# Order of the four HGRN projection GEMMs in each head group, with the weight plan reordered to match

A Trainium2 kernel in Tile, reviewed for correctness before it was run.

## The reference

~~~python
import math
import jax, jax.numpy as jnp
from jax import lax
import numpy as np
D_MODEL = 2048
BATCH = 1
SEQ = 256
DEPTH = 1
CHUNK = 64
Q_BLOCK = 128
N_MEM = 256
HG_HEADS = 16
HG_KDIM = 128
HG_VDIM = D_MODEL // HG_HEADS
HG_K = HG_HEADS * HG_KDIM
HG_V = HG_HEADS * HG_VDIM
MLA_HEADS = 16
Q_LORA = 512
KV_LORA = 512
QK_NOPE = 128
QK_ROPE = 64
V_HEAD = 128
MLA_QK = QK_NOPE + QK_ROPE
MLA_V = MLA_HEADS * V_HEAD
ROPE_THETA = 10000.0
XA_HEADS = 4
XA_HEAD_DIM = 128
XA_WIDTH = XA_HEADS * XA_HEAD_DIM
D_FF = 5632
FFN_RESIDUAL_WEIGHT = 0.5
EPS = 1e-6
IN_SPLITS = (HG_K, HG_K, HG_V, HG_V, Q_LORA, KV_LORA, QK_ROPE, D_MODEL, D_MODEL)
IN_DIM = HG_K + HG_K + HG_V + HG_V + Q_LORA + KV_LORA + QK_ROPE + D_MODEL + D_MODEL
kernel_name = 'hybrid_hgrn2_mla_macaron_sandwich_memory_block'
def rms_norm(x, g):
    xf = x.astype(jnp.float32)
    y = xf * lax.rsqrt(jnp.mean(xf * xf, axis=-1, keepdims=True) + EPS)
    return (y * g.astype(jnp.float32)).astype(x.dtype)
def rotary(x, cos, sin):
    x1, x2 = jnp.split(x, 2, axis=-1)
    return jnp.concatenate([x1 * cos - x2 * sin, x2 * cos + x1 * sin], axis=-1)
def split_columns(u):
    parts, start = [], 0
    for width in IN_SPLITS:
        parts.append(u[..., start:start + width])
        start += width
    return parts
def swiglu_half_step(x, pre_g, w_gate, w_up, w_down, post_g):
    h = rms_norm(x, pre_g)
    y = (jax.nn.silu(h @ w_gate) * (h @ w_up)) @ w_down
    return x + FFN_RESIDUAL_WEIGHT * rms_norm(y, post_g)
def hgrn2_chunk_scan(q, k, log_f, v):
    B, S, H, K = q.shape
    V = v.shape[-1]
    n = S // CHUNK
    def to_chunks(t):
        return t.reshape(B, n, CHUNK, H, t.shape[-1]).transpose(1, 0, 3, 2, 4)
    causal = jnp.tril(jnp.ones((CHUNK, CHUNK), dtype=bool))
    def step(state, inp):
        qc, kc, gc, vc = inp
        b = jnp.cumsum(gc, axis=2)
        diff = b[:, :, :, None, :] - b[:, :, None, :, :]
        decay = jnp.exp(jnp.where(causal[None, None, :, :, None], diff, -jnp.inf))
        scores = jnp.einsum('bhtk,bhsk,bhtsk->bhts', qc, kc, decay)
        o = (jnp.einsum('bhts,bhsv->bhtv', scores, vc)
             + jnp.einsum('bhtk,bhkv->bhtv', qc * jnp.exp(b), state))
        b_last = b[:, :, -1:, :]
        new_state = (jnp.exp(b_last[:, :, 0, :])[..., None] * state
                     + jnp.einsum('bhsk,bhsv->bhkv', kc * jnp.exp(b_last - b), vc))
        return new_state, o
    state0 = jnp.zeros((B, H, K, V), jnp.float32)
    _, o = lax.scan(step, state0, (to_chunks(q), to_chunks(k), to_chunks(log_f), to_chunks(v)))
    return o.transpose(1, 0, 3, 2, 4).reshape(B, S, H, V)
def chunk_causal_attention(q, k, v, scale):
    B, S, H, Dqk = q.shape
    Dv = v.shape[-1]
    nblk = S // Q_BLOCK
    qb = q.reshape(B, nblk, Q_BLOCK, H, Dqk).transpose(1, 0, 2, 3, 4)
    key_chunk = jnp.arange(S) // CHUNK
    def one_block(args):
        blk, q_blk = args
        query_chunk = (blk * Q_BLOCK + jnp.arange(Q_BLOCK)) // CHUNK
        mask = key_chunk[None, :] <= query_chunk[:, None]
        s = jnp.einsum('bqhd,bkhd->bhqk', q_blk, k, preferred_element_type=jnp.float32) * scale
        s = jnp.where(mask[None, None], s, -jnp.inf)
        p = jax.nn.softmax(s, axis=-1).astype(v.dtype)
        return jnp.einsum('bhqk,bkhd->bqhd', p, v)
    out = lax.map(one_block, (jnp.arange(nblk), qb))
    return out.transpose(1, 0, 2, 3, 4).reshape(B, S, H, Dv)
def hybrid_mixer(x, cos, sin, lb, pre_g, w_in, hg_norm_g, q_norm_g, w_q_up, kv_norm_g,
                 w_kv_up, w_branch_a, w_branch_b, w_out, post_g):
    B, S, _ = x.shape
    f32 = jnp.float32
    h = rms_norm(x, pre_g)
    u = h @ w_in
    q_hg, f_hg, i_hg, og_hg, c_q, c_kv, k_pe, gate_a, gate_b = split_columns(u)
    f_raw = f_hg.astype(f32).reshape(B, S, HG_HEADS, HG_KDIM)
    lb_h = lb.reshape(HG_HEADS, HG_KDIM)
    log_f = jnp.logaddexp(jnp.log(lb_h), jnp.log1p(-lb_h) + jax.nn.log_sigmoid(f_raw))
    k_in = (1.0 - lb_h) * jax.nn.sigmoid(-f_raw)
    q_in = jax.nn.silu(q_hg.astype(f32)).reshape(B, S, HG_HEADS, HG_KDIM)
    v_in = i_hg.astype(f32).reshape(B, S, HG_HEADS, HG_VDIM)
    o_a = hgrn2_chunk_scan(q_in, k_in, log_f, v_in).astype(x.dtype)
    o_a = (rms_norm(o_a, hg_norm_g.reshape(HG_HEADS, HG_VDIM))
           * jax.nn.silu(og_hg).reshape(B, S, HG_HEADS, HG_VDIM))
    y_a = o_a.reshape(B, S, HG_V) @ w_branch_a
    q = (rms_norm(c_q, q_norm_g) @ w_q_up).reshape(B, S, MLA_HEADS, MLA_QK)
    q_nope, q_pe = q[..., :QK_NOPE], q[..., QK_NOPE:]
    q_pe = rotary(q_pe, cos[:, :, None, :], sin[:, :, None, :])
    kv = (rms_norm(c_kv, kv_norm_g) @ w_kv_up).reshape(B, S, MLA_HEADS, QK_NOPE + V_HEAD)
    k_nope, v = kv[..., :QK_NOPE], kv[..., QK_NOPE:]
    k_pe = rotary(k_pe, cos, sin)
    q_full = jnp.concatenate([q_nope, q_pe], axis=-1)
    k_full = jnp.concatenate(
        [k_nope, jnp.broadcast_to(k_pe[:, :, None, :], (B, S, MLA_HEADS, QK_ROPE))], axis=-1)
    o_b = chunk_causal_attention(q_full, k_full, v, MLA_QK ** -0.5)
    y_b = o_b.reshape(B, S, MLA_V) @ w_branch_b
    y = jax.nn.sigmoid(gate_a) * y_a + jax.nn.sigmoid(gate_b) * y_b
    return x + rms_norm(y @ w_out, post_g)
def memory_cross_attention(x, mem, pre_g, mem_g, w_q, w_k, w_v, w_o, post_g):
    B, S, _ = x.shape
    M = mem.shape[1]
    h = rms_norm(x, pre_g)
    m = rms_norm(mem, mem_g)
    q = (h @ w_q).reshape(B, S, XA_HEADS, XA_HEAD_DIM)
    k = (m @ w_k).reshape(B, M, XA_HEADS, XA_HEAD_DIM)
    v = (m @ w_v).reshape(B, M, XA_HEADS, XA_HEAD_DIM)
    s = jnp.einsum('bqhd,bkhd->bhqk', q, k, preferred_element_type=jnp.float32) * XA_HEAD_DIM ** -0.5
    p = jax.nn.softmax(s, axis=-1).astype(v.dtype)
    o = jnp.einsum('bhqk,bkhd->bqhd', p, v).reshape(B, S, XA_WIDTH)
    return x + rms_norm(o @ w_o, post_g)
def setup_inputs(seed: int = 0) -> dict:
    key = jax.random.key(seed)
    ks = iter(jax.random.split(key, 40))
    L = DEPTH
    def w(shape, fan_in):
        return jax.random.normal(next(ks), shape, jnp.float32) * fan_in ** -0.5
    def gain(n):
        return 1.0 + 0.02 * jax.random.normal(next(ks), (L, n), jnp.float32)
    x = jax.random.normal(next(ks), (BATCH, SEQ, D_MODEL), jnp.float32)
    mem = jax.random.normal(next(ks), (BATCH, N_MEM, D_MODEL), jnp.float32)
    offset = jax.random.randint(next(ks), (BATCH, 1), 0, 64, dtype=jnp.int32) * CHUNK
    positions = (offset + jnp.arange(SEQ, dtype=jnp.int32)[None, :]).astype(jnp.int32)
    hgrn_lb_logits = 0.5 * jax.random.normal(next(ks), (L + 1, HG_K), jnp.float32)
    return {
        'x': x, 'mem': mem, 'positions': positions, 'hgrn_lb_logits': hgrn_lb_logits,
        'ffn1_pre_g': gain(D_MODEL),
        'ffn1_w_gate': w((L, D_MODEL, D_FF), D_MODEL),
        'ffn1_w_up': w((L, D_MODEL, D_FF), D_MODEL),
        'ffn1_w_down': w((L, D_FF, D_MODEL), D_FF),
        'ffn1_post_g': gain(D_MODEL),
        'mix_pre_g': gain(D_MODEL),
        'w_in': w((L, D_MODEL, IN_DIM), D_MODEL),
        'hg_norm_g': gain(HG_V),
        'mla_q_norm_g': gain(Q_LORA),
        'mla_w_q_up': w((L, Q_LORA, MLA_HEADS * MLA_QK), Q_LORA),
        'mla_kv_norm_g': gain(KV_LORA),
        'mla_w_kv_up': w((L, KV_LORA, MLA_HEADS * (QK_NOPE + V_HEAD)), KV_LORA),
        'w_branch_a': w((L, HG_V, D_MODEL), HG_V),
        'w_branch_b': w((L, MLA_V, D_MODEL), MLA_V),
        'w_out': w((L, D_MODEL, D_MODEL), D_MODEL),
        'mix_post_g': gain(D_MODEL),
        'xa_pre_g': gain(D_MODEL),
        'xa_mem_g': gain(D_MODEL),
        'xa_w_q': w((L, D_MODEL, XA_WIDTH), D_MODEL),
        'xa_w_k': w((L, D_MODEL, XA_WIDTH), D_MODEL),
        'xa_w_v': w((L, D_MODEL, XA_WIDTH), D_MODEL),
        'xa_w_o': w((L, XA_WIDTH, D_MODEL), XA_WIDTH),
        'xa_post_g': gain(D_MODEL),
        'ffn2_pre_g': gain(D_MODEL),
        'ffn2_w_gate': w((L, D_MODEL, D_FF), D_MODEL),
        'ffn2_w_up': w((L, D_MODEL, D_FF), D_MODEL),
        'ffn2_w_down': w((L, D_FF, D_MODEL), D_FF),
        'ffn2_post_g': gain(D_MODEL),
    }
def reference(x, mem, positions, hgrn_lb_logits,
              ffn1_pre_g, ffn1_w_gate, ffn1_w_up, ffn1_w_down, ffn1_post_g,
              mix_pre_g, w_in, hg_norm_g, mla_q_norm_g, mla_w_q_up, mla_kv_norm_g, mla_w_kv_up,
              w_branch_a, w_branch_b, w_out, mix_post_g,
              xa_pre_g, xa_mem_g, xa_w_q, xa_w_k, xa_w_v, xa_w_o, xa_post_g,
              ffn2_pre_g, ffn2_w_gate, ffn2_w_up, ffn2_w_down, ffn2_post_g):
    f32 = jnp.float32
    inv_freq = 1.0 / (ROPE_THETA ** (jnp.arange(0, QK_ROPE, 2, dtype=f32) / QK_ROPE))
    ang = positions.astype(f32)[..., None] * inv_freq
    cos = jnp.cos(ang).astype(x.dtype)
    sin = jnp.sin(ang).astype(x.dtype)
    lower_bounds = jnp.cumsum(jax.nn.softmax(hgrn_lb_logits.astype(f32), axis=0), axis=0)
    for l in range(DEPTH):
        x = swiglu_half_step(x, ffn1_pre_g[l], ffn1_w_gate[l], ffn1_w_up[l], ffn1_w_down[l], ffn1_post_g[l])
        x = hybrid_mixer(x, cos, sin, lower_bounds[l], mix_pre_g[l], w_in[l], hg_norm_g[l],
                         mla_q_norm_g[l], mla_w_q_up[l], mla_kv_norm_g[l], mla_w_kv_up[l],
                         w_branch_a[l], w_branch_b[l], w_out[l], mix_post_g[l])
        x = memory_cross_attention(x, mem, xa_pre_g[l], xa_mem_g[l], xa_w_q[l], xa_w_k[l],
                                   xa_w_v[l], xa_w_o[l], xa_post_g[l])
        x = swiglu_half_step(x, ffn2_pre_g[l], ffn2_w_gate[l], ffn2_w_up[l], ffn2_w_down[l], ffn2_post_g[l])
    return x
_drawn_inputs = setup_inputs
def setup_inputs(seed=0):
    import zlib
    import numpy as np
    out = dict(_drawn_inputs(seed))
    spreads = {}
    factors = {'ffn1_pre_g': 3.415,
     'ffn1_post_g': 4.918,
     'hg_norm_g': 12.54,
     'mla_q_norm_g': 8.0,
     'mla_kv_norm_g': 8.0,
     'mix_post_g': 4.222,
     'xa_pre_g': 5.15,
     'xa_mem_g': 3.366,
     'xa_post_g': 18.374,
     'ffn2_pre_g': 29.726,
     'ffn2_post_g': 46.777}
    for name, (base, spread) in spreads.items():
        noise = np.random.default_rng([zlib.crc32(name.encode()), seed]).standard_normal(out[name].shape)
        drawn = base * np.exp(spread * noise) if base else spread * noise
        out[name] = __import__('jax').numpy.asarray(drawn.astype(out[name].dtype))
    for name, factor in factors.items():
        out[name] = (out[name] * factor).astype(out[name].dtype)
    return out
~~~

## The kernel before

This version passed the check below.

Parts that the change does not touch are left out, as marked.

~~~python
import math
from contextlib import ExitStack
import concourse.bass as bass
import concourse.tile as tile
from concourse import mybir
from concourse._compat import with_exitstack
from concourse.masks import make_identity
F32 = mybir.dt.float32
F32R = mybir.dt.float32r
BF16 = mybir.dt.bfloat16
I32 = mybir.dt.int32
U8 = mybir.dt.uint8
AF = mybir.ActivationFunctionType
ALU = mybir.AluOpType
AX = mybir.AxisListType
P = 128
D = 2048
T = 256
KC = D // P
DFF = 5632
EPS = 1e-6
NBLK = DFF // 256
SEG = ((0, 12), (12, 22))
NEG = -1.0e30
SKEW = 2
HOLD = 1
TAIL = 5
WARM = 12
GCOL = {"ffn1": 0, "mix": 16, "xa": 32, "mem": 48, "ffn2": 64, "qn": 80, "kvn": 84, "hg": 88, "lb0": 104, "lb1": 120}
NGC = 136
GROW = {"ffn1": 0, "mix": 1, "xa": 2, "ffn2": 3}
class Layer:
    def __init__(self, ctx, tc, A):
        self.tc, self.nc, self.A = tc, tc.nc, A
        nc = self.nc
        ep = lambda name, bufs, **k: ctx.enter_context(tc.tile_pool(name=name, bufs=bufs, **k))
# ... lines 37 to 55 left out
        self.ident = self.cst.tile([P, P], F32, name="ident")
        make_identity(nc, self.ident)
        self.gc = self.cst.tile([P, NGC], F32, name="gc")
# ... lines 59 to 62 left out
    SLOTS = {"A": 8, "B": 6, "G": 4, "C": 5}
    def slot(self, tag, s="s", dt=F32):
        return self.sl.tile([P, 1024], dt, name=self.nm(s), tag=tag, bufs=self.SLOTS[tag])
    def tmp(self, s="t", dt=F32):
        return self.t2.tile([P, 512], dt, name=self.nm(s), tag="t")
    def sm(self, n, s="m"):
        return self.small.tile([P, n], F32, name=self.nm(s), tag=f"sm{n}", bufs=8)
    def bank(self, s="pm"):
        return self.pm.tile([P, 512], F32, name=self.nm(s), tag="m")
    def feed(self, ahead):
        nc = self.nc
        while self.ready < min(self.at + ahead, len(self.plan)):
# ... lines 75 to 77 left out
            raw = self.wraw.tile([P, n], F32, name=self.nm("raw"), tag="raw")
# ... lines 79 to 81 left out
            else:
                hi = self.wsp.tile([P, n], F32R, name=self.nm("whi"), tag="whi")
                lo = self.wsp.tile([P, n], F32R, name=self.nm("wlo"), tag="wlo")
# ... lines 85 to 87 left out
            self.ready += 1
    def weights(self, behind=False):
        with self.tc.high_priority(), self.tc.issue_after(self.last_lo.ins) if behind else ExitStack():
            self.feed(1)
        self.at += 1
        return self.q.pop(0)
    def gemm(self, act, k0, k1, name="g", head=0, tail=0, warm=0):
        nc = self.nc
        ps = [self.pg.tile([P, 512], F32, name=self.nm(name), tag="g") for _ in range(2)]
# ... lines 97 to 100 left out
        for grp in groups:
# ... lines 102 to 109 left out
            for k, m in order:
                wh, wl = w[(k - ks[0]) // 2]
                c = slice(512 * ((k - k0) % 2), 512 * ((k - k0) % 2) + 512)
                ah, al = act(k, m)
                nc.tensor.matmul(ps[m], lhsT=ah, rhs=wh[:, c], start=(k == k0), stop=False)
                nc.tensor.matmul(ps[m], lhsT=ah, rhs=wl[:, c], start=False, stop=False)
                self.last_mm = nc.tensor.matmul(ps[m], lhsT=al, rhs=wh[:, c], start=False, stop=(k == k1 - 1))
        self.settle()
        return ps
# ... lines 119 to 148 left out
    def gain_split(self, hi, lo, pieces):
        nc = self.nc
        for o, ps, g in pieces:
            ins = nc.scalar.activation(hi[:, o], ps, AF.Identity, scale=self.gc[:, g : g + 1])
        for o, ps, g in pieces:
            self.last_lo = nc.vector.scalar_tensor_tensor(lo[:, o], ps, self.gc[:, g : g + 1], hi[:, o].bitcast(F32), ALU.mult, ALU.subtract)
        return ins
    def turn(self, h, hi, lo):
# ... lines 157 to 161 left out
        def strips(x):
            for q in range(4):
                nc.scalar.activation(ov[32 * q : 32 * q + 32, :, :, x, :], bv[32 * x : 32 * x + 32, :, :, q, :], AF.Copy)
        self.defer([lambda x=x: strips(x) for x in range(4)] + [lambda: self.part_split(hi, lo, o)])
    def defer(self, jobs):
        self.later += [(self.at + 3, f) for f in jobs]
    def turn_heads(self, ps, r, func, name, swap):
        nc = self.nc
        o = self.slot("A", name)
# ... lines 171 to 175 left out
        for m in range(2):
            a, b = self.tmp("ta"), self.tmp("tb")
            nc.scalar.activation(a, ps[m], func, scale=r[m])
            nc.vector.transpose(b, a)
            self.defer([lambda b=b, m=(1 - m if swap else m), x=x: strips(b, m, x) for x in range(4)])
        return o
    def block_T(self, hi, lo, x, gcols=None, scale=None):
# ... lines 183 to 198 left out
    def sumsq(self, ss_col, src, scale=1.0):
        junk = self.jk.tile([P, 512], BF16, name=self.nm("sq"), tag="jk")
        self.nc.scalar.activation(junk[:, : src.shape[-1]], src, AF.Square, scale=scale, accum_out=ss_col)
    def step(self, xs, which, ys=None, post=None):
        nc = self.nc
        hi = [self.hp.tile([P, 1024], F32R, name=self.nm("hh"), tag="hh") for _ in range(4)]
        lo = [self.hp.tile([P, 1024], F32R, name=self.nm("hl"), tag="hl") for _ in range(4)]
# ... lines 206 to 230 left out
        def factors():
# ... lines 232 to 235 left out
            r.extend(self.rstd_tile(ss, m, D) for m in range(2))
        self.pending = [lambda j=j: block(j) for j in range(1, 4)] + [factors]
        return hi, lo, r
    def settle(self, n=4):
# ... lines 240 to 242 left out
    def load_gain(self, which, j):
        g = self.gb.tile([P, 512], F32, name=self.nm("gb"), tag="gb")
        self.nc.gpsimd.dma_start(out=g, in_=self.A["grow"][GROW[which] : GROW[which] + 1, 512 * j : 512 * j + 512].to_broadcast([P, 512]))
        return g
    def postnorm_block(self, j, m, g, y, src, ss, weight):
        self.sumsq(ss[:, m * 4 + j : m * 4 + j + 1], src)
        gain = lambda: self.nc.vector.scalar_tensor_tensor(y, src, weight, g, ALU.mult, ALU.mult)
        if j < 3:
            return gain()
        return self.rstd_tile(ss, m, D), gain
    def ffn(self, st, which, aside=None):
        nc = self.nc
        act, r = self.halves(st[0], st[1]), st[2]
        ys = [None] * 4
        ss, ry = self.sm(8, "ssy"), []
        for si, (b0, b1) in enumerate(SEG):
            quads = []
            for b in range(b0, b1):
                ps = self.gemm(act, 0, KC, "gu", head=SKEW if b == 0 else 0, warm=WARM if b == 0 else 0)
                if (b - b0) % 2 == 0:
                    tag = "A" if len(quads) < 4 else "B"
# ... lines 264 to 276 left out
            for j in range(4):
                ps = self.gemm(fa, 0, 2 * (b1 - b0), "dn", tail=TAIL if si == 1 and j == 3 else 0)
                if si == 0:
                    ys[j] = self.slot("G", "y")
# ... lines 281 to 289 left out
    def plan_ffn(self, which):
        gu, dn = self.A[which + "_gu"], self.A[which + "_dn"]
        for b0, b1 in SEG:
            self.plan += [gu[b, t] for b in range(b0, b1) for t in range(KC // 2)]
            self.plan += [dn[j, t] for j in range(4) for t in range(b0, b1)]
        n = len(self.plan)
        self.spare.update({n - 1 - i: "C" if i < 2 else "B" for i in range(4)})
    def load_x(self):
        xs = []
        for j in range(4):
            x = self.xp.tile([P, 1024], F32, name=self.nm("x"), tag="x")
# ... lines 301 to 316 left out
    def gemm_T(self, act, nk, name="gt"):
        nc = self.nc
        ps = [self.pg.tile([P, 512], F32, name=self.nm(name), tag="g") for _ in range(2)]
        for k in range(nk):
            if k % 2 == 0:
                wh, wl = self.weights()
            ah, al = act(k)
            for f in range(4):
                c = slice(512 * (k % 2) + f * P, 512 * (k % 2) + f * P + P)
                o = ps[f // 2][:, (f % 2) * 256 : (f % 2) * 256 + 256]
                first, last = k == 0 and f % 2 == 0, k == nk - 1 and f % 2 == 1
                nc.tensor.matmul(o, lhsT=wh[:, c], rhs=ah, start=first, stop=False)
                nc.tensor.matmul(o, lhsT=wh[:, c], rhs=al, start=False, stop=False)
                nc.tensor.matmul(o, lhsT=wl[:, c], rhs=ah, start=False, stop=last)
        return ps
    @staticmethod
    def whole(hi, lo):
        return lambda k: (hi[k // 4][:, (k % 4) * 256 : (k % 4) * 256 + 256], lo[k // 4][:, (k % 4) * 256 : (k % 4) * 256 + 256])
    @staticmethod
    def halves(hi, lo):
        return lambda k, m: (
            hi[k // 4][:, (k % 4) * 256 + m * P : (k % 4) * 256 + m * P + P],
            lo[k // 4][:, (k % 4) * 256 + m * P : (k % 4) * 256 + m * P + P],
        )
    def mixer_consts(self):
        nc, v, c = self.nc, self.nc.vector, self.cst
        self.lmask = c.tile([P, 12 * 64], U8, name="lmask")
# ... lines 344 to 347 left out
        self.cut = c.tile([P, 256], F32, name="cut")
# ... lines 349 to 351 left out
        self.amask = c.tile([P, 384], F32, name="amask")
# ... lines 353 to 357 left out
        self.la, self.lc = c.tile([P, 16], F32, name="la"), c.tile([P, 16], F32, name="lc")
        m, e0, e1 = (c.tile([P, 16], F32, name=n) for n in ("lbm", "lbe0", "lbe1"))
# ... lines 360 to 368 left out
        self.lca = c.tile([P, 16], F32, name="lca")
        v.tensor_tensor(self.lca, self.lc, self.la, ALU.subtract)
        pi = c.tile([P, 2], I32, name="posi")
        nc.gpsimd.dma_start(out=pi, in_=self.A["pos"])
        pf = c.tile([P, 2], F32, name="posf")
        v.tensor_copy(pf, pi)
        fr = c.tile([P, 32], F32, name="freq")
# ... lines 376 to 407 left out
        self.sin2, self.cos2 = c.tile([P, 2, 64], F32, name="sin2"), c.tile([P, 2, 64], F32, name="cos2")
# ... lines 409 to 428 left out
    def latent(self, ps, r, gkey):
        nc = self.nc
        c, ss = self.slot("C", "c"), self.sm(2, "ss")
        for m in range(2):
            nc.scalar.activation(c[:, m * 512 : m * 512 + 512], ps[m], AF.Identity, scale=r[m])
            self.sumsq(ss[:, m : m + 1], ps[m], scale=r[m])
        r2 = self.rstd(ss, 2, 512)
# ... lines 436 to 440 left out
    def key_pe(self, act, r):
        nc = self.nc
        ps = self.bank("kpe")
        wh, wl = self.weights()
        for k in range(KC):
            ah, al = act(k)
            c = slice(64 * k, 64 * k + 64)
            nc.tensor.matmul(ps[:64, :256], lhsT=wh[:, c], rhs=ah, start=(k == 0), stop=False)
            nc.tensor.matmul(ps[:64, :256], lhsT=wh[:, c], rhs=al, start=False, stop=False)
            nc.tensor.matmul(ps[:64, :256], lhsT=wl[:, c], rhs=ah, start=False, stop=(k == KC - 1))
        kt = self.tmp("kt")
        nc.vector.tensor_copy(kt[:64, :256], ps[:64, :256])
        pk = self.bank("pk")
        for m in range(2):
            nc.tensor.transpose(pk[:, m * 64 : m * 64 + 64], kt[:64, m * P : m * P + P], self.ident[:64, :64])
        kr = self.tmp("kr")
        k2 = self.tmp("k2")
        for m in range(2):
            nc.scalar.activation(kr[:, m * 64 : m * 64 + 64], pk[:, m * 64 : m * 64 + 64], AF.Identity, scale=r[m])
            for h in range(2):
                o = k2[:, m * P + h * 64 : m * P + h * 64 + 64].rearrange("p (h d) -> p h d", h=1)
                self.rotary(o, kr[:, m * 64 : m * 64 + 64].rearrange("p (h d) -> p h d", h=1), m, 1)
        pt = self.bank("pT")
        for m in range(2):
            nc.tensor.transpose(pt[:, m * P : m * P + P], k2[:, m * P : m * P + P], self.ident)
        self.kpeT = self.cst.tile([P, 512], F32, name="kpeT")
        nc.gpsimd.memset(self.kpeT, 0.0)
        for h in range(2):
            nc.vector.tensor_copy(self.kpeT[64 * h : 64 * h + 64, 256 * h : 256 * h + 256], pt[64 * h : 64 * h + 64, :256])
    def query_pe(self, ps):
        nc = self.nc
        out = self.slot("B", "qpeT")
        rot = [self.tmp("qr") for _ in range(2)]
        for m in range(2):
            self.rotary(rot[m].rearrange("p (h d) -> p h d", d=64), ps[m].rearrange("p (h d) -> p h d", d=64), m, 8)
        for half in range(2):
            pt = self.bank("pT")
            for c in range(2):
                for m in range(2):
                    nc.tensor.transpose(pt[:, c * 256 + m * P : c * 256 + m * P + P], rot[m][:, (2 * half + c) * P : (2 * half + c + 1) * P], self.ident)
            nc.scalar.activation(out[:, 512 * half : 512 * half + 512], pt, AF.Copy)
        return out
    def copies(self, ps, engine, tag="C"):
        out = self.slot(tag, "cp")
        for i in range(2):
            if engine == 0:
                self.nc.scalar.activation(out[:, 512 * i : 512 * i + 512], ps[i], AF.Copy)
            else:
                self.nc.vector.tensor_copy(out[:, 512 * i : 512 * i + 512], ps[i])
        return out
    def attend(self, g, qn, kn, qpe, value):
        nc = self.nc
        scale = 192.0 ** -0.5
        probs = []
        for h in range(4):
            c = 256 * h
            kc = 256 * (h % 2)
            pc = 256 * ((4 * g + h) // 2 % 4)
            ps = self.bank("sc")
            for m, n0 in ((0, 0), (1, P)):
                w = P + P * m
                o = ps[:, n0 : n0 + w]
                nc.tensor.matmul(o, lhsT=qn[:, c + m * P : c + m * P + P], rhs=kn[:, c : c + w], start=True, stop=False)
                nc.tensor.matmul(o, lhsT=qpe[:, pc + m * P : pc + m * P + P], rhs=self.kpeT[:, kc : kc + w], start=False, stop=True)
            s = self.tmp("s")
            nc.vector.scalar_tensor_tensor(s[:, :384], ps[:, :384], scale, self.amask, ALU.mult, ALU.add)
            mx, sums = self.sm(2, "mx"), self.sm(2, "su")
            for m, n0 in ((0, 0), (1, P)):
                nc.vector.tensor_reduce(mx[:, m : m + 1], s[:, n0 : n0 + P + P * m], axis=AX.X, op=ALU.max)
            nc.vector.tensor_scalar(mx, mx, -1.0, None, ALU.mult)
            for m, n0 in ((0, 0), (1, P)):
                sv = s[:, n0 : n0 + P + P * m]
                nc.scalar.activation(sv, sv, AF.Exp, bias=mx[:, m : m + 1], accum_out=sums[:, m : m + 1])
            nc.vector.reciprocal(sums, sums)
            for m, n0 in ((0, 0), (1, P)):
                sv = s[:, n0 : n0 + P + P * m]
                nc.vector.tensor_scalar(sv, sv, sums[:, m : m + 1], None, ALU.mult)
            probs.append(s)
        v = value()
        pts = []
        for h in range(4):
            pts.append(self.tmp("pT"))
            pt = self.bank("pT")
            for i in range(3):
                nc.tensor.transpose(pt[:, i * P : i * P + P], probs[h][:, i * P : i * P + P], self.ident)
            nc.scalar.activation(pts[h][:, :384], pt[:, :384], AF.Copy)
        hi, lo = self.slot("A", "obh", F32R), self.slot("A", "obl", F32R)
        for hp in range(2):
            po = self.bank("po")
            for hh in range(2):
                h = 2 * hp + hh
                o = po[:, hh * 256 : hh * 256 + 256]
                nc.tensor.matmul(o, lhsT=v[:, h * P : h * P + P], rhs=pts[h][:, 0:256], start=True, stop=False)
                nc.tensor.matmul(o[:, P:], lhsT=v[:, 512 + h * P : 512 + h * P + P], rhs=pts[h][:, 256:384], start=False, stop=True)
            self.part_split(hi[:, 512 * hp : 512 * hp + 512], lo[:, 512 * hp : 512 * hp + 512], po)
        return hi, lo
    def hgrn_units(self, g, act, r):
        nc = self.nc
        f = self.turn_heads(self.gemm(act, 0, KC, "hf"), r, AF.Identity, "f", False)
        q = self.turn_heads(self.gemm(act, 0, KC, "hq"), r, AF.Silu, "q", True)
        ps = self.gemm(act, 0, KC, "og")
        og = self.slot("A", "og")
        for m in range(2):
            nc.scalar.activation(og[:, m * 512 : m * 512 + 512], ps[m], AF.Silu, scale=r[m])
        ps = self.gemm(act, 0, KC, "hv")
        v = self.slot("A", "v")
        for m in range(2):
            nc.scalar.activation(v[:, m * 512 : m * 512 + 512], ps[m], AF.Identity, scale=r[m])
        return q, f, v, og
    def hgrn(self, g, q, f, v, og):
        nc, V, S = self.nc, self.nc.vector, self.nc.scalar
        h4 = lambda t: t.rearrange("p (h t) -> p h t", h=4)
        heads = [(slice(256 * h, 256 * h + 256), slice(4 * g + h, 4 * g + h + 1)) for h in range(4)]
        t1, t2 = self.slot("C", "t1"), self.slot("C", "t2")
        S.activation(t1, f, AF.Abs)
        pre = self.tc.keep_in_program_order(S.preload_act_table_set("natural_log_exp_and_others"))
        with self.tc.issue_after(pre.ins):
            S.activation(t1, t1, AF.Exp, scale=-1.0)
        S.activation(t1, t1, AF.Ln, bias=1.0)
        V.scalar_tensor_tensor(t1, f, 0.0, t1, ALU.min, ALU.subtract)
        for c, h in heads:
            S.activation(t2[:, c], t1[:, c], AF.Abs, bias=self.lca[:, h])
        S.activation(t2, t2, AF.Exp, scale=-1.0)
        S.activation(t2, t2, AF.Ln, bias=1.0)
        V.tensor_tensor(f, t1, f, ALU.subtract)
        for c, h in heads:
            V.tensor_scalar(t1[:, c], t1[:, c], self.lc[:, h], self.la[:, h], ALU.add, ALU.max)
        e = self.slot("C", "e")
        for c, h in heads:
            S.activation(e[:, c], f[:, c], AF.Exp, bias=self.lc[:, h])
        V.tensor_tensor(t1, t1, t2, ALU.add)
        b = self.slot("C", "b")
        for c, h in heads:
            V.tensor_tensor_scan(b[:, c], self.cut, t1[:, c], 0.0, ALU.mult, ALU.add)
        for c, h in heads:
            V.scalar_tensor_tensor(f[:, c], f[:, c], self.lc[:, h], b[:, c], ALU.add, ALU.subtract)
        sc = self.slot("C", "sc")
        for half in range(2):
            ps = self.bank("dg")
            for j in range(4):
                c = slice(512 * half + j * P, 512 * half + j * P + P)
                cq = slice(512 * half + (j ^ 1) * P, 512 * half + (j ^ 1) * P + P)
                nc.tensor.matmul(ps[:, j * P : j * P + P], lhsT=e[:, c], rhs=q[:, cq], start=True, stop=True)
            V.tensor_tensor(
                sc[:, 512 * half : 512 * half + 512].rearrange("p (j t) -> p j t", j=4),
                ps.rearrange("p (j t) -> p j t", j=4),
                self.ident.rearrange("p (o t) -> p o t", o=1).to_broadcast([P, 4, P]),
                ALU.mult,
            )
        for li, B in enumerate((1, 2, 4, 8, 16, 32, 64)):
            n = 64 // B
            pair = lambda t: t.rearrange("p (h x n w b) -> p h x n w b", h=4, x=2, w=2, b=B)
            flat = lambda t: t.rearrange("p (n w b) -> p n w b", w=2, b=B)
            bv, qv = pair(b), flat(q)
            k1, kq = e, self.slot("C", "e")
            ev, kv = pair(kq), flat(kq)
            if B == 1:
                for x in range(2):
                    S.activation(ev[:, :, x, :, 1, :], pair(t1)[:, :, 1 - x, :, 1, :], AF.Exp)
                S.activation(kv[:, :, 0, :], flat(k1)[:, :, 0, :], AF.Copy)
            else:
                ref = flat(b)[:, :, 0, B - 1 : B].to_broadcast([P, 512 // B, B])
                V.tensor_tensor(kv[:, :, 0, :], flat(f)[:, :, 0, :], ref, ALU.add)
                if B < 64:
                    for x in range(2):
                        V.tensor_tensor(
                            ev[:, :, x, :, 1, :], bv[:, :, 1 - x, :, 1, :],
                            bv[:, :, 1 - x, :, 0, B - 1 : B].to_broadcast([P, 4, n, B]), ALU.subtract,
                        )
                    S.activation(kq, kq, AF.Exp)
                else:
                    S.activation(kv[:, :, 0, :], kv[:, :, 0, :], AF.Exp)
                    for x in range(2):
                        S.activation(ev[:, :, x, :, 1, :], bv[:, :, 1 - x, :, 1, :], AF.Exp)
            V.tensor_tensor(kv[:, :, 1, :], kv[:, :, 1, :], qv[:, :, 1, :], ALU.mult)
            ps = self.bank("lv")
            for h in range(4):
                c = 256 * h
                nc.tensor.matmul(ps[:, h * P : h * P + P], lhsT=kq[:, c : c + P], rhs=kq[:, c + P : c + 2 * P], start=True, stop=True)
            pv = ps.rearrange("p (h n w b) -> p h n w b", h=4, w=2, b=B)
            if B < 64:
                for x in range(2):
                    c0 = 128 * li + 64 * x
                    mk = self.lmask[:, c0 : c0 + 64].rearrange("p (n b) -> p n b", b=B).unsqueeze(1).to_broadcast([P, 4, n, B])
                    V.copy_predicated(pair(sc)[:, :, x, :, 1 - x, :], mk, pv[:, :, :, 1 - x, :])
            else:
                S.activation(pair(sc)[0:64, :, 0, 0, 1, :], pv[0:64, :, 0, 1, :], AF.Copy)
                S.activation(pair(sc)[64:128, :, 1, 0, 0, :], pv[64:128, :, 0, 0, :], AF.Copy)
        scB = self.tmp("scB")
        pt = self.bank("pT")
        for h in range(4):
            nc.tensor.transpose(pt[:, h * P : h * P + P], sc[:, (2 * h + 1) * P : (2 * h + 2) * P], self.ident)
        S.activation(scB, pt, AF.Copy)
        c4 = lambda t: t.rearrange("p (h c t) -> p h c t", h=4, c=4)
        e = self.slot("C", "e")
        ev, bv, fv = c4(e), c4(b), c4(f)
        last = lambda c: bv[:, :, c, 63:64]
        l01 = self.sm(4, "l01")
        V.tensor_tensor(l01.unsqueeze(2), last(0), last(1), ALU.add)
        V.tensor_tensor(ev[:, :, 0, :], fv[:, :, 0, :], l01.unsqueeze(2).to_broadcast([P, 4, 64]), ALU.add)
# ... lines 641 to 645 left out
        V.tensor_tensor(qx.rearrange("p (h t) -> p h t", h=4), h4(q)[:, :, :P], h4(e)[:, :, P:], ALU.mult)
        ps = self.bank("lx")
        for h in range(4):
            nc.tensor.matmul(ps[:, h * P : h * P + P], lhsT=e[:, 256 * h : 256 * h + P], rhs=qx[:, h * P : h * P + P], start=True, stop=True)
        S.activation(sx, ps, AF.Copy)
        po = [self.bank("o") for _ in range(2)]
        ss = self.sm(8, "sso")
        for m in range(2):
            for h in range(4):
                o = po[m][:, h * P : h * P + P]
                c = slice(h * P, h * P + P)
                nc.tensor.matmul(o, lhsT=scB[:, c] if m else sc[:, 2 * h * P : 2 * h * P + P], rhs=v[:, m * 512 + h * P : m * 512 + h * P + P], start=True, stop=(m == 0))
                if m == 1:
                    nc.tensor.matmul(o, lhsT=sx[:, c], rhs=v[:, c], start=False, stop=True)
            for h in range(4):
                self.sumsq(ss[:, 4 * m + h : 4 * m + h + 1], po[m][:, h * P : h * P + P])
        ro = self.rstd(ss, 8, P)
        on = self.slot("C", "on")
        for m in range(2):
            for h in range(4):
                c = slice(m * 512 + h * P, m * 512 + h * P + P)
                S.activation(on[:, c], po[m][:, h * P : h * P + P], AF.Identity, scale=ro[:, 4 * m + h : 4 * m + h + 1])
        V.tensor_tensor(on, on, og, ALU.mult)
        tag = "B" if g < 3 else "C"
        hi, lo = self.slot(tag, "oah", F32R), self.slot(tag, "oal", F32R)
        self.block_T(hi, lo, on, gcols=GCOL["hg"] + 4 * g)
        return hi, lo
    def gate(self, act, rh, tag):
        ps = self.gemm(act, 0, KC, "gate")
        o = self.slot(tag, "gt")
        for m in range(2):
            self.nc.scalar.activation(o[:, m * 512 : m * 512 + 512], ps[m], AF.Tanh, scale=rh[:, m : m + 1])
        return o
    def mixer(self, st):
        nc, V = self.nc, self.nc.vector
        hh, hl, r = st
        act, actT = self.halves(hh, hl), self.whole(hh, hl)
        cqT = self.latent(self.gemm(act, 0, KC, "cq", head=SKEW, warm=WARM), r, "qn")
        ckT = self.latent(self.gemm(act, 0, KC, "ck"), r, "kvn")
        rh = self.sm(2, "rh")
        for m in range(2):
            V.tensor_scalar(rh[:, m : m + 1], r[m], 0.5, None, ALU.mult)
        qpe = [self.query_pe(self.gemm(self.halves(*cqT), 0, 4, "qr")) for _ in range(2)]
        self.key_pe(actT, r)
        ob = []
        for g in range(4):
            qn = self.copies(self.gemm_T(self.whole(*cqT), 4, "qn"), 0)
            kn = self.copies(self.gemm_T(self.whole(*ckT), 4, "kn"), 1)
            value = lambda: self.copies(self.gemm(self.halves(*ckT), 0, 4, "vv"), 0, "G")
            ob.append(self.attend(g, qn, kn, qpe[g // 2], value))
        gb = [self.gate(act, rh, "G") for _ in range(4)]
        oa = []
        ys = gb
        oba = self.halves([o[0] for o in ob], [o[1] for o in ob])
        for j in range(4):
            ps = self.gemm(oba, 0, KC, "bb")
            for m in range(2):
                s = slice(m * 512, m * 512 + 512)
                V.scalar_tensor_tensor(gb[j][:, s], gb[j][:, s], 1.0, ps[m], ALU.add, ALU.mult)
        for g in range(4):
            gr = self.hgrn_units(g, act, r)
            oa.append(self.hgrn(g, *gr))
        ga = [self.gate(act, rh, "A") for _ in range(4)]
        oaa = self.halves([o[0] for o in oa], [o[1] for o in oa])
        hi = [self.hp.tile([P, 1024], F32R, name=self.nm("yh"), tag="hh") for _ in range(4)]
        lo = [self.hp.tile([P, 1024], F32R, name=self.nm("yl"), tag="hl") for _ in range(4)]
        for j in range(4):
            ps = self.gemm(oaa, 0, KC, "ba")
            for m in range(2):
                s = slice(m * 512, m * 512 + 512)
                V.scalar_tensor_tensor(ga[j][:, s], ga[j][:, s], 1.0, ps[m], ALU.add, ALU.mult)
                V.tensor_tensor(ys[j][:, s], ys[j][:, s], ga[j][:, s], ALU.add)
            self.block_T(hi[j], lo[j], ys[j], scale=0.5)
        mT = self.memory()
        return self.project(self.halves(hi, lo), KC, "mix"), mT
    def project(self, act, nk, which):
        ss, ry, ys = self.sm(8, "ssy"), [], []
        for j in range(4):
            ps = self.gemm(act, 0, nk, "wo", tail=min(SKEW, nk // 2) if j == 3 else 0)
            y = self.slot("G", "yo")
            g = self.load_gain(which, j)
            for m in range(2):
                ry.append(self.postnorm_block(j, m, g, y[:, m * 512 : m * 512 + 512], ps[m], ss, 1.0))
            ys.append(y)
        return ys, ry[-2:]
    def plan_mixer(self):
        A = self.A
        win = lambda u: [A["win"][u, t] for t in range(KC // 2)]
        pl = win(16) + win(17)
        short = lambda k, j: [A[k][j, t] for t in range(2)]
        pl += short("qup_r", 0) + short("qup_r", 1) + [A["wkpe"]]
        for g in range(4):
            pl += short("qup_n", g) + short("kup", g) + short("vup", g)
        for j in range(4):
            pl += win(22 + j)
        group = lambda g: win(4 + g) + win(g) + win(12 + g) + win(8 + g)
        full = lambda k: [A[k][j, t] for j in range(4) for t in range(KC // 2)]
        pl += full("wbb") + group(0) + group(1) + group(2) + group(3)
        for j in range(4):
            pl += win(18 + j)
        pl += full("wba") + full("wo")
        self.plan += pl
    def memory(self):
        nc = self.nc
        ms = []
        for j in range(4):
            x = self.slot("B", "mem")
            for m in range(2):
                nc.sync.dma_start(out=x[:, m * 512 : m * 512 + 512], in_=self.A["mem"][m * P : m * P + P, 512 * j : 512 * j + 512])
            ms.append(x)
        ss = self.sm(8, "ss")
        for j in range(4):
            for m in range(2):
                self.sumsq(ss[:, m * 4 + j : m * 4 + j + 1], ms[j][:, m * 512 : m * 512 + 512])
        s2 = self.sm(2, "s2")
        nc.vector.tensor_reduce(s2, ss.rearrange("p (m j) -> p m j", m=2), axis=AX.X, op=ALU.add)
        r = self.rstd(s2, 2, D)
        hi, lo = [], []
        for j in range(4):
            for m in range(2):
                s = slice(m * 512, m * 512 + 512)
                nc.scalar.activation(ms[j][:, s], ms[j][:, s], AF.Identity, scale=r[:, m : m + 1])
            hi.append(self.slot("A", "mh", F32R))
            lo.append(self.slot("A", "ml", F32R))
            self.block_T(hi[j], lo[j], ms[j], gcols=GCOL["mem"] + 4 * j)
        return hi, lo
    def xattn(self, st, mT):
        nc, V, S = self.nc, self.nc.vector, self.nc.scalar
        self.settle()
        hh, hl, r = st
        scale = 128.0 ** -0.5
        rs, nrs = self.sm(2, "rs"), self.sm(2, "nrs")
        for m in range(2):
            V.tensor_scalar(rs[:, m : m + 1], r[m], scale, None, ALU.mult)
            V.tensor_scalar(nrs[:, m : m + 1], r[m], -scale, None, ALU.mult)
        kT = self.copies(self.gemm_T(self.whole(*mT), KC, "xk"), 1)
        qT = self.copies(self.gemm_T(self.whole(hh, hl), KC, "xq"), 0)
        probs = []
        for h in range(4):
            c = 256 * h
            ps = self.bank("sc")
            for m in range(2):
                nc.tensor.matmul(ps[:, 256 * m : 256 * m + 256], lhsT=qT[:, c + m * P : c + m * P + P], rhs=kT[:, c : c + 256], start=True, stop=True)
            mx, su = self.sm(2, "mx"), self.sm(2, "su")
            V.tensor_reduce(mx, ps.rearrange("p (m k) -> p m k", m=2), axis=AX.X, op=ALU.max)
            V.tensor_tensor(mx, mx, nrs, ALU.mult)
            s = self.tmp("s")
            for m in range(2):
                S.activation(s[:, 256 * m : 256 * m + 256], ps[:, 256 * m : 256 * m + 256], AF.Exp, scale=rs[:, m : m + 1], bias=mx[:, m : m + 1], accum_out=su[:, m : m + 1])
            V.reciprocal(su, su)
            for m in range(2):
                V.tensor_scalar(s[:, 256 * m : 256 * m + 256], s[:, 256 * m : 256 * m + 256], su[:, m : m + 1], None, ALU.mult)
            probs.append(s)
        pts = []
        for h in range(4):
            pts.append(self.tmp("pT"))
            pt = self.bank("pT")
            for kt in range(2):
                for m in range(2):
                    nc.tensor.transpose(pt[:, kt * 256 + m * P : kt * 256 + m * P + P], probs[h][:, m * 256 + kt * P : m * 256 + kt * P + P], self.ident)
            S.activation(pts[h], pt, AF.Copy)
        v = self.copies(self.gemm(self.halves(*mT), 0, KC, "xv"), 0)
        hi, lo = self.slot("B", "xoh", F32R), self.slot("B", "xol", F32R)
        po = [self.bank("po") for _ in range(2)]
        for kt in range(2):
            for h in range(4):
                nc.tensor.matmul(
                    po[h // 2][:, (h % 2) * 256 : (h % 2) * 256 + 256], lhsT=v[:, kt * 512 + h * P : kt * 512 + h * P + P],
                    rhs=pts[h][:, kt * 256 : kt * 256 + 256], start=(kt == 0 and h % 2 == 0), stop=(kt == 1 and h % 2 == 1),
                )
        for hp in range(2):
            self.part_split(hi[:, 512 * hp : 512 * hp + 512], lo[:, 512 * hp : 512 * hp + 512], po[hp])
        return self.project(self.halves([hi], [lo]), 4, "xa")
    def plan_xattn(self):
        A = self.A
        for k in ("xak", "xaq", "xav"):
            self.plan += [A[k][0, t] for t in range(KC // 2)]
        self.plan += [A["xao"][j, t] for j in range(4) for t in range(2)]
        n = len(self.plan)
        self.spare.update({n - 1: "C", n - 2: "C"})
@with_exitstack
def kernel_body(ctx, tc, A, out):
    L = Layer(ctx, tc, A)
    L.plan_ffn("ffn1")
    L.plan_mixer()
    L.plan_xattn()
    L.plan_ffn("ffn2")
    xs = L.load_x()
    y = L.ffn(L.step(xs, "ffn1"), "ffn1", L.mixer_consts)
    y, mT = L.mixer(L.step(xs, "mix", *y))
    y = L.xattn(L.step(xs, "xa", *y), mT)
    y = L.ffn(L.step(xs, "ffn2", *y), "ffn2")
    L.finish(xs, *y, out)
def kernel(**inputs):
    import numpy as np
    import concourse.bacc as bacc
    from concourse.bass_utils import run_bass_kernel_spmd
    get = lambda n: np.asarray(inputs[n])
    w = lambda n: get(n)[0]
    def pack(a):
        k, n = a.shape
        return np.ascontiguousarray(a.reshape(k // 256, 2, P, n // 512, 512).transpose(3, 0, 2, 1, 4)).reshape(n // 512, k // 256, P, 1024)
    def pair(a, b):
        k = a.shape[0]
        return pack(np.concatenate([a.reshape(k, -1, 256), b.reshape(k, -1, 256)], axis=2).reshape(k, -1))
    col = lambda a: a.reshape(-1, P).T
    win = w("w_in")
    ends = np.cumsum([0, 2048, 2048, 2048, 2048, 512, 512, 64, 2048, 2048])
    sec = [win[:, ends[i] : ends[i + 1]] for i in range(9)]
    qup = w("mla_w_q_up").reshape(512, 16, 192)
    kvup = w("mla_w_kv_up").reshape(512, 16, 256)
# ... lines 857 to 869 left out
    arrays = {
# ... lines 871 to 883 left out
        "ffn2_dn": pack(w("ffn2_w_down")),
        "win": np.concatenate([pack(sec[i]) for i in (0, 1, 2, 3, 4, 5, 7, 8)]),
        "wkpe": sec[6].reshape(KC, P, 64).transpose(1, 0, 2).reshape(P, 1024),
        "qup_n": pack(qup[:, :, :128].reshape(512, 2048)),
        "qup_r": pack(qup[:, :, 128:].reshape(512, 1024)),
# ... lines 889 to 897 left out
    }
    nc = bacc.Bacc("TRN2", target_bir_lowering=False, num_devices=1)
    feed, A = {}, {}
    for n, a in arrays.items():
        a = np.ascontiguousarray(a)
        feed[f"in_{n}_dram"] = a
        A[n] = nc.dram_tensor(f"in_{n}_dram", a.shape, mybir.dt.from_np(a.dtype), kind="ExternalInput").ap()
    out = nc.dram_tensor("out_0_dram", (T, D), F32, kind="ExternalOutput").ap()
# ... lines 906 to 910 left out
~~~

## The change

Each HGRN head group projects its forget logits, queries, output gate and values from the same normalised activations. The change issues the query and output-gate projections first. The forget projection then runs just before the values, and the scan that consumes both follows. The weight plan's `group` lambda is permuted the same way, so the streamed weight tiles still arrive in the order in which the GEMMs take them.

~~~diff
--- before.py
+++ after.py
@@ -535,14 +535,14 @@
             self.part_split(hi[:, 512 * hp : 512 * hp + 512], lo[:, 512 * hp : 512 * hp + 512], po)
         return hi, lo
     def hgrn_units(self, g, act, r):
         nc = self.nc
-        f = self.turn_heads(self.gemm(act, 0, KC, "hf"), r, AF.Identity, "f", False)
         q = self.turn_heads(self.gemm(act, 0, KC, "hq"), r, AF.Silu, "q", True)
         ps = self.gemm(act, 0, KC, "og")
         og = self.slot("A", "og")
         for m in range(2):
             nc.scalar.activation(og[:, m * 512 : m * 512 + 512], ps[m], AF.Silu, scale=r[m])
+        f = self.turn_heads(self.gemm(act, 0, KC, "hf"), r, AF.Identity, "f", False)
         ps = self.gemm(act, 0, KC, "hv")
         v = self.slot("A", "v")
         for m in range(2):
             nc.scalar.activation(v[:, m * 512 : m * 512 + 512], ps[m], AF.Identity, scale=r[m])
@@ -737,9 +737,9 @@
         for g in range(4):
             pl += short("qup_n", g) + short("kup", g) + short("vup", g)
         for j in range(4):
             pl += win(22 + j)
-        group = lambda g: win(4 + g) + win(g) + win(12 + g) + win(8 + g)
+        group = lambda g: win(g) + win(12 + g) + win(4 + g) + win(8 + g)
         full = lambda k: [A[k][j, t] for j in range(4) for t in range(KC // 2)]
         pl += full("wbb") + group(0) + group(1) + group(2) + group(3)
         for j in range(4):
             pl += win(18 + j)
~~~

## The check

The check is the build for the chip, then a run in the instruction-level simulator with its race detector on. The run must end, and the outputs must be finite and agree with the reference within bounds. The ways it can end:

A. it passes
B. a data race: two accesses to the same memory (SBUF, PSUM or DRAM) that nothing orders, a PSUM bank conflict among them
C. a semaphore race: a wait that different increments can meet, or an increment or clear that is not ordered with a wait and can change what the wait sees
D. deadlock or hang: instructions wait on each other for ever, whether the build finds the cycle, the simulator stops, or the run times out
E. NaN or inf turns up in an output or on the way
F. wrong values: finite, but they differ from the reference by more than the check allows
G. a read of memory that was never written or still holds another tile's data, or an access out of bounds
H. the build refuses the kernel: no space, an operand or instruction that the hardware rules do not allow, or a check of the builder such as low-precision accumulation
I. the chip stops the program with an error

## The review, before the run

**Weight stream against consumers.** `win` concatenates the sections as q 0-3, f 4-7, i 8-11, og 12-15. The new plan is `win(g) + win(12 + g) + win(4 + g) + win(8 + g)`, and the new code runs hq, og, hf, hv. Each GEMM takes 8 tiles, 32 per group, so the queue stays aligned. Safe.

**Return order and layout.** `return q, f, v, og` matches `hgrn(g, q, f, v, og)`. The swap flags travel with their calls (`"q", True`, `"f", False`). Safe.

**Slots of tag A (8).** First writes per group are now q, og, f, v, four slots as before. Group g+2 needs what group g releases, and group 0 needs `ob`, which the "bb" GEMMs finish reading. No cycle appears. The outputs `oah`/`oal` still use B for three groups and C for the last.

**tmp tiles.** Each `turn_heads` takes two `a` and two `b`. The two calls are now one GEMM further apart, so tmp pressure falls.

**PSUM.** Every `gemm` still takes two banks of tag "g", its first matmul starts the group, and the evacuations are tile-tracked. Unchanged.

**Activation tables.** The two Silus stand together, and `preload_act_table_set` keeps its place in `hgrn`. Numerics are unchanged.

**Deferred strip copies: least trusted.** `turn_heads` does not write its result when it returns. It transposes into `b` and then calls `self.defer([lambda b=b, ...: strips(b, m, x) for x in range(4)])` for both values of m. That makes eight jobs, all stamped `self.at + 3`. The call tracing those jobs is in the omitted part of `gemm`. Neither `weights`, `gemm_T` nor `hgrn` drains `later`. The `self.settle()` at the end of each GEMM is the counterpart of `self.pending`, not visibly of `later`.

Cutting the work into single strips with one shared stamp makes sense only if the GEMM loop releases them at a limited rate, most plausibly one per weight tile. The same reading fits `turn`, whose five jobs fit an eight-tile GEMM after a delay of three.

Old order, counting tiles from the end of hf:
- f's jobs run at tiles 3 to 10, over hq and og.
- q's jobs are stamped 8+3 = 11 and run at 11 to 18, over og and hv.
- hv ends at tile 24, so everything is traced before `hgrn` reads.

New order, counting from the end of hq:
- q's jobs run at tiles 3 to 10, over og and hf.
- hf ends at 16, so f's jobs are stamped 19.
- hv ends at 24. Tiles 19 to 24 release six jobs, or five if the test precedes the increment.
- Two or three strips of f remain untraced.

`hgrn` then opens with `S.activation(t1, f, AF.Abs)` over all 1024 columns. Tile orders only what has been traced, so it cannot make this read wait for a write that appears later in the code. The missing strips would be emitted in the next group's hq GEMM, after f has been consumed. In group 0 the slot last held an `obh` or `obl` tile, so the unwritten columns still belong to an earlier tile. The simulator refuses such a read.

If the omitted loop drains every due job at once, or two per tile, f is complete by tile 19 or 22 and the kernel passes. No visible line settles this. The job granularity favours the single-job reading. The old order also left f and q two or more GEMMs of slack, and the new one leaves f only one.

**Races and semaphores.** All synchronisation comes from Tile, and the change adds no manual dependency.

Chances: A 0.39, B 0.02, C 0.01, D 0.04, E 0.06, F 0.04, G 0.41, H 0.02, I 0.01.

Forecast: G

## The result

The version read memory that it had not written, or went out of bounds.

~~~text
RuntimeError: Attempt to read data for sbuf tensor f_1729_9414 (id: 1566) accessed memory that's potentially conflicting with
  - obh_1319_7170 (line 65, id: 1212)
~~~

## Why

**Fault.** In group order q, og, f, v, `hgrn` reads f before all the instructions that write f have been traced. The line responsible is the moved call `f = self.turn_heads(self.gemm(act, 0, KC, "hf"), r, AF.Identity, "f", False)`, which now has one GEMM, hv, between itself and `return q, f, v, og`.

**Why position matters.** `turn_heads` returns `o` before it is filled. For each m it traces an activation and a transpose into `b`. It then hands the writes of `o` to `self.defer([lambda b=b, ... strips(b, m, x) for x in range(4)])`. That is eight jobs per call, each stamped `self.at + 3` by `defer`. Later GEMMs must trace them, in lines that are left out.

**Arithmetic.** Each of these GEMMs takes 8 weight tiles. Take a rate of one job per tile, in order.

| | Old order, tiles counted from the end of hf | New order, tiles counted from the end of hq |
|---|---|---|
| First eight jobs | f: 3 to 10 | q: 3 to 10 |
| Second eight jobs | q: stamped 11, 11 to 18 | f: hf ends at 16, so stamped 19 |
| End of hv | 24, all traced | 24, at most six of eight traced |

The old order left six tiles to spare. The new order is short by two or three strips.

**From there to the message.** `hgrn` reads all of f, first in code order with `S.activation(t1, f, AF.Abs)`. Tile orders a read only after writes already traced, so the late strips become writes that come after the read.

The strips traced in time gave f a slot of tag "A". The unwritten part still holds the bytes of the tile that had the slot before. The message names that tile: `f_1729_9414` conflicts with `obh_1319_7170`. `obh` is also a tag "A" tile, made in `attend` through the `slot` method, which is where line 65 falls.

**What has nothing to do with it.** The `group` lambda in the plan matches the new GEMM order, and its permutation is needed. The swap flags and return order are consistent. og and v are written directly by activations on the GEMM's banks, so their own contents do not depend on `later`.

**Repair.** No repaired version is shown. The smallest one with a run behind it is to undo both hunks, since the version before passed. Two others keep the deferral:

- Order q, f, og, v, with the plan as `win(g) + win(4 + g) + win(12 + g) + win(8 + g)`. By the count above f's jobs would run at tiles 11 to 18 of 24. Not run.
- Trace, in order, and remove everything left in `self.later` just before `return q, f, v, og`. This removes the dependence on the rate, and should cure this fault, because every writer of f then precedes its readers. Not run.

**What the evidence does not settle.** The release rate is in omitted lines. One job per tile fits both runs; releasing all due jobs at once, or two per tile, would have completed f and does not fit the failure. The message names neither the reading instruction nor the head group. Group 0 is the likely one, because the `ob` tiles are the last tag "A" tiles before it and the same shortfall arises there first.

## On a chip

Yes, it would do harm: no wait can hold the read for writes that come after it in the program, so part of the forget logits would be old data of the slot's earlier tile (`obh` in the reported case) and the scan would compute wrong values from them. This rests on the code; nothing shown was run on a chip.

## The review in hindsight

The forecast was right, and the deciding step was the tile count: "f's jobs are stamped 19", against hv ending at 24, with eight strips to place. It rested on noticing that `turn_heads` returns an unfilled tile and that Tile cannot order a read after a write traced later. It also named the kind of tile that would turn up in the slot, and the message confirms `obh`.

Some statements went slightly further than the print: that the tracing call is in the omitted part of `gemm`, and that neither `weights` nor `hgrn` drains `later`. `feed`, which `weights` calls, and `hgrn` also have lines left out. For `hgrn` it did no harm, because the lines from the start of `hgrn` to the first read of f are all printed. The near-even split between A and G reflects the omitted release rate.

## What to carry to other kernels

When a helper returns a tile whose writes are queued for later tracing, its distance from the first reader is part of its correctness. Before moving such a call, count the jobs, the delay in their stamp, and the steps that remain before the reader. Tile orders a read only after writes that come earlier in the code, so a late job is not waited for. A matching weight stream and unchanged data flow do not show that a reorder is safe.
